# A change to a kernel

A Trainium2 kernel in Tile. Each change is traced through the code before it is run; then its result is given, and at the end why.

## The inputs

From the reference program:

~~~python
D_MODEL = 1024
BATCH = 1
SEQ = 1024
DEPTH = 1
CHUNK = 64
LEFT_CHUNKS = 8
BAND = (LEFT_CHUNKS + 1) * CHUNK
ATT_HEADS = 8
ATT_HEAD_DIM = 64
ATT_WIDTH = ATT_HEADS * ATT_HEAD_DIM
MAX_REL_DIST = 128
SGU_CHUNK = 128
SGU_GROUPS = 4
SGU_WIDTH = 512
SGU_GROUP_DIM = SGU_WIDTH // SGU_GROUPS
N_BRANCHES = 2
IN_WIDTH = 3 * ATT_WIDTH + 2 * SGU_WIDTH + N_BRANCHES * D_MODEL
D_FF = -(-(8 * D_MODEL) // (3 * 256)) * 256
EPS = 1e-6
kernel_name = "hybrid_chunk_attn_sgu_block"
_first_inputs = setup_inputs
_narrow_inputs = setup_inputs
~~~

The reference program's inputs, by name, type and shape:

~~~text
x: float32 [1, 1024, 1024]
norm_mix: float32 [1, 1024]
w_in: float32 [1, 1024, 4608]
att_rel_bias: float32 [1, 8, 257]
sgu_norm_gain: float32 [1, 512]
sgu_norm_bias: float32 [1, 512]
sgu_w: float32 [1, 4, 128, 128]
sgu_b: float32 [1, 4, 128]
w_br_att: float32 [1, 512, 1024]
w_br_sgu: float32 [1, 512, 1024]
b_gate: float32 [1, 2, 1024]
w_out: float32 [1, 1024, 1024]
norm_ffn: float32 [1, 1024]
w_ffn_in: float32 [1, 1024, 5632]
w_ffn_out: float32 [1, 2816, 1024]
norm_final: float32 [1024]
~~~

## The kernel

This version passes the check below. Parts that the changes do not touch are left out, as marked.

~~~python
from contextlib import ExitStack
from itertools import chain
import numpy as np
import concourse.bass as bass
import concourse.tile as tile
from concourse import mybir
from concourse._compat import with_exitstack
from concourse.masks import make_identity
F32 = mybir.dt.float32
F32R = mybir.dt.float32r
AF = mybir.ActivationFunctionType
OP = mybir.AluOpType
P = 128
D = 1024
S = 1024
KB = D // P
HALF = 512
NT = S // P
HEADS = 8
DH = 64
PAIRS = HEADS // 2
BANDT = 5
GROUPS = 4
DFF = 2816
FB = DFF // P
PARTS = 3
LAST = FB - 6 * PARTS
TAKE_F = (0, 2, 1, 2, 0, 2, 3, 2, 2, 4, 2, 1)
TAKE_G = (0, 2, 1, 1, 1, 3, 2, 2, 2, 2, 2, 1, 1, 1, 1, 1, 1, 2, 1, 1, 2, 0, 3)
EARLY = (0, 0, 0, 2, 2, 0, 0)
POOL_LO = (0, 2, 6)
SUMS = (0, 0, 1, 2, 2, 2, 0, 1, 3, 3, 1, 0, 1, 0, 0, 0, 0, 0, 0, 0)
LAZY = (0, 0, 1, 1, 1, 1, 1, 1, 1, 1, 1, 1, 1, 1, 1, 1, 1, 1, 1, 1)
TAKE = (2, 2, 1, 1, 1, 1, 1, 1, 1, 1, 1, 1, 1, 1, 1, 1, 1, 1, 1, 1)
LOW_G = ((0, 1, 1, 1, 0, 1, 0, 1, 1, 1, 0, 1, 0, 1, 1, 1, 0, 1, 0, 1, 1), (1, 0, 0, 0, 0, 1, 1, 0, 1, 0, 0, 1, 0, 0, 1, 0, 1, 1, 0, 0, 1))
SHARES = (((4, 5), (4, 4)), ((4, 3), (4, 4)), ((4, 3), (6, 4)), ((4, 4), (3, 3)))
WAKE = 18
SUM_AT, SPREAD_AT = 12, 8
EPS = 1e-6
NEG = -1e30
GELU_A = 0.044715
GELU_C = 0.7978845608028654
@with_exitstack
def encoder_block(ctx: ExitStack, tc: tile.TileContext, xT, w_in, w_v, w_vs, w_att, w_sgu, w_out,
                  w_ffn_in, w_ffn_out, rel, sgu_wT, sgu_rows, sgu_b, vecs, out):
    nc = tc.nc
    PSUM = bass.MemoryType.PSUM
    const = ctx.enter_context(tc.tile_pool(name="const", bufs=1))
    slots = ctx.enter_context(tc.tile_pool(name="slots", bufs=36))
    wpool = ctx.enter_context(tc.tile_pool(name="wpool", bufs=2))
    tmps = ctx.enter_context(tc.tile_pool(name="tmps", bufs=4))
    small = ctx.enter_context(tc.tile_pool(name="small", bufs=4))
    dram = ctx.enter_context(tc.tile_pool(name="dram", bufs=1, space=bass.MemoryType.DRAM))
    mixer = ctx.enter_context(ExitStack())
    more = mixer.enter_context(tc.tile_pool(name="more", bufs=4))
    ps_d = ctx.enter_context(tc.tile_pool(name="ps_d", bufs=2, space=PSUM))
    banks = ctx.enter_context(ExitStack())
    ps_w = banks.enter_context(tc.tile_pool(name="ps_w", bufs=1, space=PSUM))
    ctx.enter_context(tc.manual_schedule())
    def slot(name, shape=(P, S), dt=F32, pool=slots):
        return pool.tile(list(shape), dt, name=name, tag="slot")
    def tmp(name):
        return tmps.tile([P, HALF], F32, name=name, tag="tmp")
    halves = (slice(0, HALF), slice(HALF, S))
    psum = {"wide": ps_w, "dense": [(ps_d, "dense", 2)], "n": 0}
    def dense_ps(name):
        pools = psum["dense"]
        psum["n"] += 1
        pool, tag, bufs = pools[psum["n"] % len(pools)]
        return pool.tile([P, HALF], F32, name=name, tag=tag, bufs=bufs)
    def wide_ps(name, tag, shape=(P, S)):
        if psum["wide"] is None:
            return dense_ps(name)
        return psum["wide"].tile(list(shape), F32, name=name, tag=tag, bufs=1 + (tag == "v"))
    units = []
    def block(name, src, cols, keep=None, lo_engine=None):
        units.append(dict(name=name, src=src, cols=cols, keep=keep, lo_engine=lo_engine))
        return units[-1]
    state = {"dma": 0, "split": 0, "current": None, "due": None}
    def two_slots(name, pool=slots):
        return [slot(f"{name}_{part}", dt=F32R, pool=pool) for part in ("hi", "lo")]
    def hi_lo_slot(name):
        t = slot(name, (P, 2, HALF), F32R)
        return t[:, 0], t[:, 1]
    def weight_parts(name, pool=wpool):
        return [pool.tile([P, D], F32R, name=f"{name}_{part}", tag=part) for part in ("hi", "lo")]
    def dma_to(n):
        while state["dma"] < min(n, len(units)):
            u = units[state["dma"]]
            u["raw"] = wpool.tile([P, u["cols"]], F32, name=u["name"] + "_raw", tag="raw")
            nc.sync.dma_start(u["raw"], u["src"])
            state["dma"] += 1
# ... lines 93 to 105 left out
    def split_to(n):
        while state["split"] < min(n, len(units)):
            drain(state["current"] or split_unit(D))
    def split_some():
        if state["current"] is None and state["split"] < min(state["due"], len(units)):
            state["current"] = split_unit(HALF)
        if state["current"] is not None:
            next(state["current"], 0)
    def split_soon(n):
        if state["due"] is None:
            split_to(n)
        else:
            state["due"] = n
    def begin(u):
        n = units.index(u)
        split_to(n + 1)
        dma_to(n + 3)
        split_soon(n + 2)
    def split(dst, src, lo_engine=None):
        hi, lo = dst
        nc.scalar.copy(hi, src)
        (lo_engine or nc.gpsimd).tensor_tensor(out=lo, in0=src, in1=hi.bitcast(F32), op=OP.subtract)
    def passes(u, k, rhs):
        hi, lo = rhs
        wh, wl = u["hi"][:, k * P:(k + 1) * P], u["lo"][:, k * P:(k + 1) * P]
        return ((wh, hi), (wh, lo), (wl, hi))
    def half_unit(u, rhs, s, ps):
        kc = len(rhs)
        for k in range(kc):
            for i, (w, x) in enumerate(passes(u, k, rhs[k])):
                nc.tensor.matmul(ps, w, x[:, s], start=k == 0 and i == 0, stop=k == kc - 1 and i == 2)
                yield
    def put_low(low):
        engine, lo, src, hi = low.pop(0)
        engine.tensor_tensor(out=lo, in0=src, in1=hi, op=OP.subtract)
    def multiply(ps, weights, blocks, first):
        wh, wl = weights
        last = len(blocks) - 1
        for k, (hi, lo) in enumerate(blocks):
            ws = slice(k * P, (k + 1) * P)
            for n, (w, x) in enumerate(((wh, hi), (wh, lo), (wl, hi))):
                nc.tensor.matmul(ps, w[:, ws], x, start=first and k == 0 and n == 0, stop=k == last and n == 2,
                                 skip_group_check=True)
    pending = []
    def late_ops(keep, n=None):
        while len(pending) > keep and n != 0:
            if next(pending[0], 0) == 0:
                pending.pop(0)
            elif n is not None:
                n -= 1
    def dense(u, rhs, evac):
        begin(u)
        for half in range(2):
            ps = dense_ps(f"{u['name']}_{half}")
            s = slice(half * HALF, (half + 1) * HALF)
            late_ops(1)
            yield from half_unit(u, rhs, s, ps)
            if half:
                split_soon(units.index(u) + 3)
            ops = evac(half, s, ps)
            if ops is not None:
                pending.append(ops)
    def take(gen, n):
        for _ in range(n):
            if next(gen, 0) == 0:
                return
    def drain(*gens):
        for g in gens:
            for _ in g:
                pass
# ... lines 176 to 191 left out
    vec = const.tile([P, 40], F32, name="vec")
    nc.sync.dma_start(vec, vecs)
    g_mix, g_ffn, g_fin, b_gate = vec[:, 0:8], vec[:, 8:16], vec[:, 16:24], vec[:, 24:40]
    ident = const.tile([P, P], F32, name="ident")
    make_identity(nc, ident)
    ones = const.tile([P, 1], F32, name="ones")
    nc.gpsimd.memset(ones, 1.0)
    minus_half = const.tile([P, NT], F32, name="minus_half")
    nc.gpsimd.memset(minus_half, -0.5)
    def inverse_rms(name, ss, n):
        a = small.tile([P, n], F32, name=name + "_a", tag="rms_a")
        y = small.tile([P, n], F32, name=name + "_y", tag="rms_y")
        t = small.tile([P, n], F32, name=name + "_t", tag="rms_t")
        nc.vector.tensor_scalar(a, ss, 1.0 / D, EPS, op0=OP.mult, op1=OP.add)
        return newton(y, a, t)
    def newton(y, a, t):
        nc.gpsimd.tensor_tensor(out=y, in0=a, in1=minus_half[:, :a.shape[1]], op=OP.pow)
        nc.vector.scalar_tensor_tensor(t, y, -0.5, y, op0=OP.mult, op1=OP.mult)
        nc.vector.tensor_tensor(out=t, in0=t, in1=a, op=OP.mult)
        nc.vector.scalar_tensor_tensor(y, t, 1.5, y, op0=OP.add, op1=OP.mult)
        return y
    def sum_features(name, acc, n, tag="v"):
        ps = wide_ps(name, tag, (P, HALF if tag == "v" else S))
        for i in range(n):
            nc.tensor.matmul(ps[:, i:i + 1], acc[:, i * P:(i + 1) * P], ones, start=True, stop=True)
        return ps[:, :n]
    def spread(cols, ps, n):
        for i in range(n):
            nc.tensor.transpose(ps[:, i * P:(i + 1) * P], cols[:, i:i + 1].to_broadcast([P, P]), ident)
    xg = []
    acc = slot("acc")
    def load_x(k, parts=1):
        x.append(slot(f"x{k}"))
        xg.append((slot(f"xh{k}", dt=F32R), slot(f"xl{k}", dt=F32R)))
        for s in halves if parts == 2 else (slice(0, S),):
            nc.sync.dma_start(x[k][:, s], xT[k * P:(k + 1) * P, s])
            yield 1
            hi, lo = (part[:, s] for part in xg[k])
            nc.scalar.activation(hi, x[k][:, s], AF.Copy, scale=g_mix[:, k:k + 1])
            nc.vector.scalar_tensor_tensor(lo, x[k][:, s], g_mix[:, k:k + 1], hi.bitcast(F32),
                                           op0=OP.mult, op1=OP.subtract)
    def square_x(k):
        q = acc if k == 0 else slot(f"xq{k}")
        if k in POOL_SQUARES:
            nc.gpsimd.tensor_tensor(out=q, in0=x[k], in1=x[k], op=OP.mult)
        else:
            nc.scalar.activation(q, x[k], AF.Square)
        if k:
            nc.vector.tensor_tensor(out=acc, in0=acc, in1=q, op=OP.add)
    def load_first(c0, c1):
        s = slice(c0 * P, c1 * P)
        for u in (qw[0], kw[0]):
            if c0 == 0:
                for part in ("raw", "hi", "lo"):
                    u[part] = wpool.tile([P, D], F32 if part == "raw" else F32R, name=u["name"] + part, tag=part)
            nc.sync.dma_start(u["raw"][:, s], u["src"][:, s])
        yield 1
        for u in (qw[0], kw[0]):
            hi, lo, raw = (u[part][:, s] for part in ("hi", "lo", "raw"))
            nc.scalar.copy(hi, raw)
            nc.gpsimd.tensor_tensor(out=lo, in0=raw, in1=hi.bitcast(F32), op=OP.subtract)
    awake = wide_ps("awake", "s")[:, :P]
    warm = small.tile([P, 1], F32, name="warm", tag="warm", bufs=1)
    nc.scalar.activation(warm, ones, AF.Square)
    POOL_SQUARES = (2, 3)
# ... lines 257 to 274 left out
    for _ in range(WAKE):
# ... lines 276 to 283 left out
    def project(ps, pieces, t):
        for k in range(KB):
            u, i = pieces[k // 2], k % 2
            wh, wl = (u[part][:, i * HALF:(i + 1) * HALF] for part in ("hi", "lo"))
            hi, lo = (x[:, t * P:(t + 1) * P] for x in xg[k])
            for n, (a, b) in enumerate(((hi, wh), (hi, wl), (lo, wh))):
                nc.tensor.matmul(ps, a, b, start=k == 0 and n == 0, stop=k == KB - 1 and n == 2)
                yield
# ... lines 292 to 295 left out
    rstd_tok = const.tile([P, NT], F32, name="rstd_tok")
    def head_operands(j):
        return {n: slot(f"{n}{j}", dt=F32R) for n in ("qa", "qb", "ka", "kb", "kl")}
    def q_evac(o):
        def evac(half, s, ps):
            t = tmp("qt")
            nc.vector.scalar_tensor_tensor(t, ps, DH ** -0.5, rstd[:, s], op0=OP.mult, op1=OP.mult)
            yield 1
            nc.scalar.copy(o["qa"][:DH, s], t[:DH])
            yield 1
            nc.scalar.copy(o["qb"][DH:, s], t[DH:])
            yield 1
            nc.gpsimd.tensor_tensor(out=o["qa"][DH:, s], in0=t[:DH], in1=o["qa"][:DH, s].bitcast(F32), op=OP.subtract)
            nc.gpsimd.tensor_tensor(out=o["qb"][:DH, s], in0=t[DH:], in1=o["qb"][DH:, s].bitcast(F32), op=OP.subtract)
        return evac
# ... lines 311 to 355 left out
    def load_bias(h):
        b = apool.tile([P, band], F32, name=f"bias{h}", tag="bias", bufs=3)
        nc.sync.dma_start(b[:, 3 * P:], rel[h])
        biases[h] = b
    def fill_bias(h):
        b = biases[h]
        nc.scalar.copy(b[:, :3 * P], b[:, 3 * P:3 * P + 1].to_broadcast([P, 3 * P]))
        nc.gpsimd.memset(b[DH:, :64], NEG)
        nc.gpsimd.memset(b[:DH, band - 64:], NEG)
    steps = [(2 * j + n, (t + 4 * n) % NT) for j in range(PAIRS) for t in range(NT) for n in range(2)]
    live = {}
    def scores(i):
# ... lines 368 to 373 left out
        parts = 2 if nb == BANDT else 1
# ... lines 375 to 381 left out
        p = apool.tile([P, band], F32, name=f"p{i}", tag="p")
        low, tot, inv = (small.tile([P, 1], F32, name=f"{n}{i}", tag=n) for n in ("low", "tot", "inv"))
# ... lines 384 to 389 left out
    def exponents(i):
        e = live[i]
        nc.scalar.activation(e["p"], e["p"], AF.Exp, bias=e["low"], scale=-1.0, accum_out=e["tot"])
        nc.vector.reciprocal(e["inv"], e["tot"])
        nc.vector.tensor_scalar(e["p"], e["p"], e["inv"], None, op0=OP.mult)
    pairs = {}
    def turn(i):
# ... lines 397 to 402 left out
        if t % 2 == 0:
            pairs[h] = apool.tile([P, 2, band], F32R, name=f"pth{i}", tag="pth")
        hi = pairs[h][:, t % 2]
        lo = apool.tile([P, band], F32R, name=f"ptl{i}", tag="ptl")
# ... lines 407 to 413 left out
        hi, lo = e["pt"]
# ... lines 415 to 443 left out
    def put_values(i):
        h, t = steps[i]
        if t % 2 == 0:
            return
        ps = outs.pop(h)
        r = slice((h % 2) * DH, (h % 2) * DH + DH)
        dst = att[h // 2][r, (t - 1) * P:(t + 1) * P]
        low = apool.tile([P, 2 * P], F32, name=f"low{i}", tag="low", bufs=1)[:DH]
        nc.scalar.copy(low, ps[DH:])
        nc.vector.tensor_tensor(out=dst, in0=ps[:DH], in1=low, op=OP.add)
    def project_pair(j):
        qk[j] = head_operands(j)
        yield from dense(qw[j], xg, q_evac(qk[j]))
        yield from dense(kw[j], xg, k_evac(qk[j]))
    def gelu_ops(x):
        a = tmp("gelu")
        def cubic():
            nc.scalar.activation(a, x, AF.Square)
            yield 1
            nc.vector.tensor_scalar(a, a, GELU_A, 1.0, op0=OP.mult, op1=OP.add)
            yield 1
            nc.gpsimd.tensor_tensor(out=a, in0=a, in1=x, op=OP.mult)
            yield 1
            yield 1
        def rest(dst):
            nc.scalar.activation(a, a, AF.Tanh, scale=GELU_C)
            yield 1
            nc.vector.scalar_tensor_tensor(dst, a, 1.0, x, op0=OP.add, op1=OP.mult)
            yield 1
        return cubic, rest
    gu = []
    def project_u(g):
        def evac(half, s, ps):
            if half == 0:
                gu.append(slot(f"gu{g}", pool=more if g < 2 else slots))
            x = tmp("ux")
            nc.vector.tensor_tensor(out=x, in0=ps, in1=rstd[:, s], op=OP.mult)
            yield 1
            cubic, rest = gelu_ops(x)
            yield from cubic()
            yield from rest(gu[g][:, s])
        yield from dense(uw[g], xg, evac)
    early = {}
    def early_gate(b):
        def evac(half, s, ps):
            if half == 0:
                early[b] = slot(f"early{b}", pool=more if b else slots)
            nc.vector.tensor_tensor(out=early[b][:, s], in0=ps, in1=rstd[:, s], op=OP.mult)
            if b:
                gate_of_first(b, s)
        return evac
    def gate_of_first(b, s):
        gate = early[b][:, s]
        nc.scalar.activation(gate, gate, AF.Sigmoid, bias=b_gate[:, KB * b:KB * b + 1])
    with tc.tile_pool(name="apool", bufs=2) as apool:
# ... lines 499 to 542 left out
    late = mixer.enter_context(tc.tile_pool(name="late", bufs=6))
    psum.update(dense=[(ps_d, "dense", 2)] * 2 + [(ps_w, "v", 2)] * 2, n=-1)
    vh = []
    rows = slot("rows", (P, 2, HALF))
# ... lines 547 to 550 left out
    def gate_values():
# ... lines 552 to 556 left out
        agg = small.tile([P, NT, 2], F32, name="agg", tag="agg", bufs=1)
        scale = small.tile([P, NT], F32, name="lnr", tag="lnr", bufs=1)
        rest = {}
        def gelu_end(t):
            y = vh[t // 2][:, t % 2]
            drain(rest.pop(t)(y))
            stats = small.tile([P, 6], F32, name=f"stats{t}", tag="stats")
            nc.vector.bn_stats(stats, y)
            nc.vector.bn_aggr(agg[:, t], stats)
        def deviations(t0, n):
            a, s = (small.tile([P, n], F32, name=f"ln{x}{t0}", tag=f"ln{x}") for x in "as")
            r = scale[:, t0:t0 + n]
            nc.vector.tensor_scalar(a, agg[:, t0:t0 + n, 1], 0.25, EPS, op0=OP.mult, op1=OP.add)
            newton(r, a, s)
            nc.vector.tensor_scalar(r, r, 0.5, None, op0=OP.mult)
        def normalize(t):
            y = vh[t // 2][:, t % 2]
            nc.vector.scalar_tensor_tensor(y, y, agg[:, t, 0:1], rows[:, 0], op0=OP.subtract, op1=OP.mult)
            nc.vector.scalar_tensor_tensor(y, y, scale[:, t:t + 1], rows[:, 1], op0=OP.mult, op1=OP.add)
# ... lines 576 to 602 left out
    def mix_positions(g):
        pair = sgu[g] = two_slots(f"sgu{g}")
        mp = wide_ps(f"mix{g}", "st"[g % 2], (P, NT, P))
        for t in range(NT):
            nc.tensor.matmul(mp[:, t], vh[t // 2][:, t % 2, g * P:(g + 1) * P], mix[:, 0, g], start=True, stop=True)
        for half in range(2):
            s = slice(half * HALF, (half + 1) * HALF)
            m = tmp("mixed")
            nc.vector.tensor_tensor(out=m.rearrange("p (n t) -> p n t", n=4), in0=mp[:, 4 * half:4 * half + 4],
                                    in1=mix[:, 1, g][:, None, :].to_broadcast([P, 4, P]), op=OP.add)
            nc.vector.scalar_tensor_tensor(m, m, 0.5, gu[g][:, s], op0=OP.mult, op1=OP.mult)
            split([d[:, s] for d in pair], m)
    branch = {(b, half): [] for b in range(2) for half in range(2)}
    def of_branch(b, half, j):
        return branch[b, half][j // 2][:, j % 2]
    first_half = [None] * KB
    def split_merged(js):
        for j in js:
            if first_half[j - j % 2] is None:
                tiles = [slot(f"merged{part}{j}", (P, 2, HALF), F32R) for part in ("hi", "lo")]
                for n in range(2):
                    first_half[j - j % 2 + n] = [t[:, n] for t in tiles]
            nc.scalar.copy(first_half[j][0], of_branch(0, 0, j))
        yield 1
        for j in js:
            hi, lo = first_half[j]
            nc.vector.tensor_tensor(out=lo, in0=of_branch(0, 0, j), in1=hi.bitcast(F32), op=OP.subtract)
    def branch_evac(b, j):
        def evac(half, s, ps):
            if j % 2 == 0:
                branch[b, half].append(slot(f"br{b}_{half}_{j}", (P, 2, HALF)))
            dst = of_branch(b, half, j)
            if j:
                nc.scalar.copy(dst, ps)
            else:
                nc.vector.tensor_tensor(out=dst, in0=ps, in1=early[b][:, s], op=OP.mult)
                if b:
                    sum_ = of_branch(0, half, 0)
                    nc.gpsimd.tensor_tensor(out=sum_, in0=sum_, in1=dst, op=OP.add)
        return evac
    right_m, xn, low_m = {}, [], []
    def at(k, half):
        return xn[k][half] if k == KB - 1 else xn[k][:, halves[half]]
    def put_m(name, k, src, tiles, n, engine=nc.vector):
        hi, lo = (t[:, n] for t in tiles)
        right_m.setdefault(name, []).append((hi, lo))
        nc.scalar.copy(hi, src)
        low_m.append((engine, lo, src, hi.bitcast(F32)))
        if len(low_m) > 1:
            put_low(low_m)
    def minus(dst, a, b):
        nc.vector.tensor_tensor(out=dst, in0=a, in1=b, op=OP.subtract)
    def gate_operands():
        raw, tiles = [], None
# ... lines 657 to 659 left out
        def norm(k, s):
            last = k == KB - 1
            dst = tmp("xn7")[:, :] if last and s == halves[1] else raw[k][:, s]
            nc.vector.scalar_tensor_tensor(dst, raw[k][:, s], g_mix[:, k:k + 1], rstd[:, s], op0=OP.mult, op1=OP.mult)
            return dst
# ... lines 665 to 721 left out
        for n, _ in enumerate(dense(bw[0, j], attT, branch_evac(0, j))):
# ... lines 723 to 732 left out
    ps_f = ctx.enter_context(tc.tile_pool(name="ps_f", bufs=6, space=PSUM))
# ... lines 734 to 741 left out
    def load_gate(b, j, half=None):
        if j < KB:
            src = w_in[12 + KB * b + j]
            if b:
                raws_m[b, j, half] = places[:, half]
                nc.sync.dma_start(raws_m[b, j, half], src[:, halves[half]])
            else:
                t = wpool.tile([P, D], F32, name=f"wg{b}_{j}", tag="raw")
                nc.sync.dma_start(t, src)
                raws_m[b, j, 0], raws_m[b, j, 1] = (t[:, s] for s in halves)
    def prepare_m(n):
        while state_m["next"] < min(n, len(order_m)):
# ... lines 754 to 757 left out
            a11, a12, a21, a22 = (raws_m.get((b, j, half)) for b in range(2) for half in range(2))
            def combine(dst, op, x, y):
                nc.vector.tensor_tensor(out=dst, in0=x, in1=y, op=op)
                return dst
            if p == "6":
                live_m[j]["s3"] = combine(late.tile([P, HALF], F32, name=f"s3_{j}", tag="s3", bufs=1), OP.subtract, a11, a21)
# ... lines 764 to 776 left out
    def product_m(i):
        p, j = order_m[i]
        e = live_m[j]
        name, first = (f"p{p}", True) if p in "12" else bank_of[p]
        if first:
            e[name] = dense_ps(f"m{name}_{j}")
        multiply(e[name], [x[:, i % 2 * HALF:(i % 2 + 1) * HALF] for x in parts_m[i // 2]], right_m[moving[p]], first)
    def collect_m(i):
        p, j = order_m[i]
        e = live_m[j]
        def gate(b, x, src):
            nc.scalar.activation(x, src, AF.Sigmoid, bias=b_gate[:, KB * b + j:KB * b + j + 1])
        def op(engine, out, x, y, op):
            engine.tensor_tensor(out=out, in0=x, in1=y, op=op)
        vector, pool = nc.vector, nc.gpsimd if j < KB - 1 else nc.vector
        def whole():
            js = {2: (0, 1), 3: (2, 3), 5: (4, 5), 6: (6,), 7: (7,)}.get(j, ())
            if js:
                yield 1
                yield from split_merged(js)
                for n in js:
                    yield 1
                    dst = of_branch(0, int(n > 3), n % 4)
                    pool.tensor_tensor(out=dst, in0=of_branch(0, 1, n), in1=dst, op=OP.subtract)
        if p == "1":
            e["s"] = of_branch(1, j - 1, 0) if j < 3 else late.tile([P, HALF], F32, name=f"p1_{j}", tag="p1", bufs=1)
# ... lines 803 to 842 left out
        for n, _ in enumerate(dense(bw[1, j], sgu, branch_evac(1, j))):
# ... lines 844 to 855 left out
    def load_w(j):
        pool = wpool if j in (0, 2) else fpool if j in (4, 6) else None
        raws_w[j] = slot(f"wo{j}") if pool is None else pool.tile([P, D], F32, name=f"wo{j}", tag="raw")
        nc.sync.dma_start(raws_w[j], w_out[j])
    def combine_w(r):
        (a11, a12), (a21, a22) = ([raws_w[2 * r + row][:, s] for s in halves] for row in range(2))
        kept_w[r] = slot(f"wo_s{r}", (P, 2, HALF))
        s1, s4 = (kept_w[r][:, n] for n in range(2))
        minus_w[r] = combine(f"wo_s3_{r}", OP.subtract, a11, a21)
        yield 1
        nc.vector.tensor_tensor(out=s1, in0=a21, in1=a22, op=OP.add)
        yield 1
        minus(a11, s1, a11)
        yield 1
        minus(s4, a12, a11)
        yield 1
# ... lines 872 to 887 left out
    def operands_w():
        low, tiles = [], {}
        def put_w(name, k, src):
            if k % 2 == 0:
                tiles[name] = [slot(f"{name}w{x}{k}", (P, 2, HALF), F32R) for x in "hl"]
            hi, lo = (t[:, k % 2] for t in tiles[name])
            right_w.setdefault(name, []).append((hi, lo))
            nc.scalar.copy(hi, src)
            low.append((nc.gpsimd if k == 2 and name != "t2" else nc.vector, lo, src, hi.bitcast(F32)))
            if len(low) > 1:
                put_low(low)
        def m(half, k):
            return of_branch(0, half, k)
        for k in range(4):
            t2 = late.tile([P, HALF], F32, name=f"t2_{k}", tag="s3", bufs=1) if k == 0 else tmp(f"t2_{k}")
# ... lines 903 to 913 left out
    for i, (p, j) in enumerate(order_m):
# ... lines 915 to 923 left out
        for g in pending[:]:
            if next(g, 0) == 0:
                pending.remove(g)
        g = collect_m(i)
        if next(g, 0):
            pending.append(g)
        take(ending, (4, 3, 3, 3, 2, 2)[i] if i < 6 else 0)
    while pending:
        for g in pending[:]:
            if next(g, 0) == 0:
                pending.remove(g)
    mixer.close()
    ffn = ctx.enter_context(ExitStack())
    fpool = ffn.enter_context(tc.tile_pool(name="fpool", bufs=2))
    def ftmp(name):
        return fpool.tile([P, HALF], F32, name=name, tag="ftmp", bufs=6)
    h = []
    h_dram = dram.tile([KB, P, S], F32, name="h_dram")
    act_dram = dram.tile([FB, P, S], F32, name="act_dram")
    def add_squares(acc, x, first, engine):
        if first:
            nc.scalar.activation(acc, x, AF.Square)
            return
        q = tmp("sq")[:, :x.shape[1]]
        nc.scalar.activation(q, x, AF.Square)
        engine.tensor_tensor(out=acc, in0=acc, in1=q, op=OP.add)
    def residual(j):
        if j < KB:
            h.append(slot(f"h{j}"))
            nc.sync.dma_start(h[j], xT[j * P:(j + 1) * P, :])
    def operand(name):
        return [[slot(f"{name}{part}{i}", (P, 2, HALF), F32R) for i in range(2)] for part in "hl"]
    def put(name, k, src, lo_engine):
        split([x[k // 2][:, k % 2] for x in right[name]], src, lo_engine)
    right = {}
    exact = [slot(f"exact{i}", (P, 2, HALF)) for i in range(KB // 2)]
    def normed(k, s, bc, dst):
        nc.vector.scalar_tensor_tensor(dst, h[k][:, s], g_ffn[:, k:k + 1], bc, op0=OP.mult, op1=OP.mult)
    AHEAD = 4
    order = [("1", 0)] + [x for f in range(1, AHEAD) for x in (("1", f), ("2", f - 1))] + [("2", AHEAD - 1)]
    for f in range(FB):
        order += [("5", f)] * (f == 0 or f >= AHEAD) + [("6", f), ("3", f), ("7", f)]
        if f + 1 < AHEAD:
            order += [("5", f + 1), ("4", f)]
        elif f + 1 < FB:
            order += [("1", f + 1), ("4", f), ("2", f + 1)]
        else:
            order += [("4", f)]
    raws, sums, parts, state_f = {}, {}, {}, {"next": 0}
    def load_raw(f, i):
        name = f"f{'gu'[i]}{f}"
        pool = (fpool, wpool)[i if f < 2 else 1 - f % 2]
        t = slot(name) if 2 <= f < AHEAD else pool.tile([P, D], F32, name=name, tag="raw")
        nc.sync.dma_start(t, w_ffn_in[i * FB + f])
        raws.setdefault(f, []).append(t)
    def load_pair(f):
        if f < FB:
            load_raw(f, 0)
            load_raw(f, 1)
    def combine(name, op, x, y):
        t = fpool.tile([P, HALF], F32, name=name, tag="sum", bufs=3)
        nc.vector.tensor_tensor(out=t, in0=x, in1=y, op=op)
        return t
    def prepare_to(n):
        while state_f["next"] < min(n, len(order)):
            i = state_f["next"]
            p, f = order[i]
            if i % 2 == 0:
                parts[i // 2] = weight_parts(f"w{i}", (fpool, fpool, wpool, wpool)[i // 2 % 4])
            (g0, g1), (u0, u1) = ((x[:, :HALF], x[:, HALF:]) for x in (raws[f][0], raws[f][-1]))
            if p == "5":
                src = sums["s1"] = combine(f"s1_{f}", OP.add, u0, u1)
            elif p == "6":
                src = sums["s2"] = combine(f"s2_{f}", OP.subtract, sums["s1"], g0)
            elif p == "3":
                src = combine(f"s4_{f}", OP.subtract, g1, sums["s2"])
            elif p == "7":
                src = combine(f"s3_{f}", OP.subtract, g0, u0)
            else:
                src = {"1": g0, "2": g1, "4": u1}[p]
            c = slice(i % 2 * HALF, (i % 2 + 1) * HALF)
            split([x[:, c] for x in parts[i // 2]], src)
            if (p, f) == ("7", 1):
                load_pair(5)
            if p == "4" and (f == 1 or f > 3):
                load_pair(4 if f == 1 else f + 2)
            state_f["next"] += 1
    acc = [ftmp("acc0"), ftmp("acc1")]
    right_w.update(b11=first_half[:4], b21=first_half[4:])
    lazy = []
    def finish_row(j, half, first=False, last=False):
# ... lines 1015 to 1017 left out
        else:
            q = tmp("sq")
            nc.scalar.activation(q, x, AF.Square)
            if last:
                do_lazy(99)
            lazy.append(lambda: (nc.vector if last else nc.gpsimd).tensor_tensor(out=acc[half], in0=acc[half], in1=q, op=OP.add))
            if last:
                do_lazy(99)
        if half:
            nc.sync.dma_start(h_dram[j], h[j])
    def do_lazy(n):
        for _ in range(min(n, len(lazy))):
            lazy.pop(0)()
    def add_to(j, half, x, engine=nc.vector):
        dst = h[j][:, halves[half]]
        engine.tensor_tensor(out=dst, in0=dst, in1=x, op=OP.add)
    def collect_w(i):
# ... lines 1035 to 1037 left out
        if p == "1":
            x = ftmp(f"p1w{r}")
            nc.scalar.copy(x, ps)
            for row, half in ((1, 0), (0, 1), (1, 1)):
                lazy.append(lambda j=2 * r + row, half=half: add_to(j, half, x, nc.gpsimd))
        elif p == "2":
            add_to(2 * r, 0, ps)
            finish_row(2 * r, 0, r == 0)
        elif p == "6":
            add_to(2 * r, 1, ps)
        elif p == "7":
            add_to(2 * r + 1, 1, ps)
        elif p == "4":
            add_to(2 * r + 1, 0, ps)
            finish_row(2 * r + 1, 0, last=r == 3)
        elif p == "5":
            add_to(2 * r + 1, 1, ps)
            finish_row(2 * r + 1, 1, r == 0)
# ... lines 1056 to 1064 left out
    def first_operands(k):
        if k % 4 == 0:
            right[("b11", "b21")[k // 4]] = operand(("b11", "b21")[k // 4])
        blk = exact[k // 2][:, k % 2]
        normed(k, halves[0], bc, blk)
        put(("b11", "b21")[k // 4], k % 4, blk, nc.gpsimd if k in POOL_LO else nc.vector)
    AHEAD_W = [3] * 14 + [5] * 14
    combining = chain(*(combine_w(r) for r in range(4)))
    STAGE = order_w.index(("5", 0))
    for i, (p, r) in enumerate(order_w):
# ... lines 1075 to 1083 left out
        if n == 3:
            for f in range(AHEAD):
                load_raw(f, 0)
        if n == 6:
# ... lines 1088 to 1095 left out
        if n == 1:
            ps2 = dense_ps("bc2_0")
            spread(cols, ps2, 4)
            bc = ftmp("bc")
            nc.scalar.copy(bc, ps2)
        collect_w(i)
        take(combining, SUMS[i] if i < 20 else 0)
        do_lazy(LAZY[i] if i < 20 else 1)
        take(others_w, TAKE[i] if i < 20 else 9)
        for k in ((), (0,), (1,), (2,), (3,), (4,), (5,), (6, 7))[n] if n >= 0 else ():
            first_operands(k)
    live = {}
    def product(i):
        p, f = order[i]
        e = live.setdefault(f, {})
        name, first = bank_of[p]
        if first:
            e[name] = dense_ps(f"{name}_{f}")
        multiply(e[name], [x[:, i % 2 * HALF:(i % 2 + 1) * HALF] for x in parts[i // 2]],
                 [[x[k // 2][:, k % 2] for x in right[moving[p]]] for k in range(4)], first)
        if i % 2:
            del parts[i // 2]
    def store_act(f, half, x):
        nc.sync.dma_start(act_dram[f][:, halves[half]], x)
    def collect(i):
        p, f = order[i]
        e = live[f]
        if p == "1":
            if f < 2:
                e["sg"] = [ftmp(f"p1_{f}"), ftmp(f"g0_{f}")]
            else:
                t = slot(f"sg{f}", (P, 2, HALF))
                e["sg"] = [t[:, 0], t[:, 1]]
            nc.scalar.copy(e["sg"][0], e["c1"])
        elif p == "2":
            nc.scalar.activation(e["sg"][1], e["c1"], AF.Silu)
        elif p == "5":
            e["p15"] = ftmp(f"p15_{f}")
            nc.scalar.copy(e["p15"], e["c3"])
            nc.gpsimd.tensor_tensor(out=e["p15"], in0=e["p15"], in1=e["sg"][0], op=OP.add)
        elif p == "6":
            e["g"] = tmp(f"g{f}")
            nc.vector.tensor_tensor(out=e["g"], in0=e["c2"], in1=e["sg"][0], op=OP.add)
        elif p == "3":
            nc.vector.tensor_tensor(out=e["g"], in0=e["c3"], in1=e["g"], op=OP.add)
            nc.scalar.activation(e["g"], e["g"], AF.Silu)
        elif p == "7":
            u = tmp(f"u1_{f}")
            nc.vector.tensor_tensor(out=u, in0=e["c2"], in1=e["p15"], op=OP.add)
            nc.vector.tensor_tensor(out=u, in0=u, in1=e["g"], op=OP.mult)
            store_act(f, 1, u)
        else:
            u = tmp(f"u0_{f}")
            nc.vector.tensor_tensor(out=u, in0=e["c2"], in1=e["sg"][0], op=OP.add)
            nc.vector.tensor_tensor(out=u, in0=u, in1=e["sg"][1], op=OP.mult)
            store_act(f, 0, u)
            del live[f]
    b12, t12, b22 = [], [], []
    def at(tiles, k):
        return tiles[k // 2][:, k % 2]
    def fill(tiles, name):
        tiles.extend(slot(f"{name}{i}", (P, 2, HALF)) for i in range(2))
    def other_operands(bc):
        low = []
        def put_later(name, k, src):
            hi, lo = (x[k // 2][:, k % 2] for x in right[name])
            nc.scalar.copy(hi, src)
            low.append((nc.vector if k % 2 else nc.gpsimd, lo, src, hi.bitcast(F32)))
            if len(low) > 1:
                put_low(low)
        fill(b12, "b12")
        fill(t12, "t12")
        right["t1"] = operand("t1")
        for k in range(4):
            normed(k, halves[1], bc, at(b12, k))
            nc.vector.tensor_tensor(out=at(t12, k), in0=at(b12, k), in1=at(exact, k), op=OP.subtract)
            put_later("t1", k, at(t12, k))
            yield 1
        fill(b22, "b22f")
        right["t2"] = operand("t2")
        for k in range(4):
            normed(4 + k, halves[1], bc, at(b22, k))
            nc.vector.tensor_tensor(out=at(t12, k), in0=at(b22, k), in1=at(t12, k), op=OP.subtract)
            put_later("t2", k, at(t12, k))
            yield 1
        right["b22"] = operand("b22")
        for k in range(4):
            put_later("b22", k, at(b22, k))
            yield 1
        for name, tiles, x, y in (("t3", b12, b22, b12), ("t4", exact[2:], exact[2:], t12)):
            right[name] = operand(name)
            for k in range(4):
                nc.vector.tensor_tensor(out=at(tiles, k), in0=at(x, k), in1=at(y, k), op=OP.subtract)
                put_later(name, k, at(tiles, k))
                yield 1
        put_low(low)
    others = iter(())
    last_pair = order.index(("4", FB - 2))
    for i in range(last_pair - 5):
        prepare_to(i + 4)
        product(i)
        collect(i)
        if i == 0:
            load_raw(2, 1)
            load_raw(3, 1)
            cols = inverse_rms("rms2_1", sum_features("ss2_1", acc[1], 4), 4)
        if i == 1:
            bc = dense_ps("bc2_1")
            spread(cols, bc, 4)
            others = other_operands(bc)
        take(others, TAKE_F[i] if i < len(TAKE_F) else 2)
    order_g = [(0, r, p) for p, r in (("1", 0), ("1", 1), ("1", 2), ("2", 0), ("1", 3), ("2", 1), ("2", 2), ("2", 3))]
    order_g += [(c, r, p) for c in range(PARTS) for r in range(4) for p in ("1652734" if c else "65734")]
    fo = [block(f"fo{j}", w_ffn_out[j][:, PARTS * 6 * P:], LAST * P, keep=hi_lo_slot,
                lo_engine=nc.vector if j == 1 else None) for j in range(KB)]
    staged, right_g, act = {}, {}, {}
    W3 = 3 * P
    def stage_act(f):
        staged[f] = slot(f"stage{f}")
        nc.sync.dma_start(staged[f], act_dram[f])
    def operands_g(c):
        low = []
        one, two = ([staged.pop(6 * c + 3 * i + k) for k in range(3)] for i in range(2))
        x = {n: [t[:, halves[h]] for t in ts] for n, ts, h in
             (("b11", one, 0), ("b12", one, 1), ("b21", two, 0), ("b22", two, 1))}
        x.update(t1=x["b11"], t2=x["b11"], t3=x["b12"], t4=x["b21"])
        sums = dict(t1=("b12", "b11"), t2=("b22", "t1"), t3=("b22", "b12"), t4=("b21", "t2"))
        n = 0
        for name in ("b11", "t1", "t2", "b21", "t3", "b22", "t4") if c else ("b11", "b21", "t1", "t2", "t3", "b22", "t4"):
            right_g[c, name] = []
            for k in range(3):
                src = x[name][k]
                if name in sums:
                    y, z = (x[m][k] for m in sums[name])
                    nc.vector.tensor_tensor(out=src, in0=y, in1=z, op=OP.subtract)
                hi, lo = hi_lo_slot(f"{name}_{c}_{k}")
                right_g[c, name].append((hi, lo))
                nc.scalar.copy(hi, src)
                low.append((nc.vector if LOW_G[min(c, 1)][n] else nc.gpsimd, lo, src, hi.bitcast(F32)))
                n += 1
                if len(low) > 1:
                    put_low(low)
                yield 1
        put_low(low)
    rows_g, parts_g, sums_g, state_g = {}, {}, {}, {"next": 0}
    def load_rows(n):
        c, r = n // 4, n % 4
        if c < PARTS:
            rows_g[c, r] = []
            for j in (2 * r, 2 * r + 1):
                t = slot(f"fo{c}_{j}") if r % 2 or n == 2 else wpool.tile([P, D], F32, name=f"fo{c}_{j}", tag="raw")
                nc.sync.dma_start(t[:, :2 * W3], w_ffn_out[j][:, c * 2 * W3:(c + 1) * 2 * W3])
                rows_g[c, r].append(t)
    def prepare_g(n):
        while state_g["next"] < min(n, len(order_g)):
            i = state_g["next"]
            c, r, p = order_g[i]
            s_g = sums_g.setdefault(r, {})
            (a11, a12), (a21, a22) = ((t[:, :W3], t[:, W3:2 * W3]) for t in rows_g[c, r])
            def combine(name, op, x, y):
                t = tmp(f"{name}_{i}")[:, :W3]
                nc.vector.tensor_tensor(out=t, in0=x, in1=y, op=op)
                return t
            if p == "6":
                s_g["s1"] = combine("s1", OP.add, a21, a22)
                src = s_g["s2"] = combine("s2", OP.subtract, s_g["s1"], a11)
            elif p == "3":
                src = combine("s4", OP.subtract, a12, s_g["s2"])
            elif p == "7":
                src = combine("s3", OP.subtract, a11, a21)
            else:
                src = {"1": a11, "2": a12, "4": a22, "5": s_g.get("s1")}[p]
            t = wpool.tile([P, D], F32R, name=f"g{i}", tag=("hi", "lo")[i % 2])
            parts_g[i] = t[:, :W3], t[:, HALF:HALF + W3]
            split(parts_g[i], src)
            if p == "4":
                load_rows(4 * c + r + 2 if c else {0: 4, 3: 5}.get(r, 4 * PARTS))
            state_g["next"] += 1
    banks_g = {}
    def product_g(i):
        c, r, p = order_g[i]
        name, first = bank_of[p]
        if first:
            banks_g[name, r] = dense_ps(f"{name}_{c}_{r}")
        multiply(banks_g[name, r], parts_g.pop(i), right_g[c, moving[p]], first)
    def collect_g(i):
        c, r, p = order_g[i]
        if p == "1" and c == 0:
            nc.scalar.copy(first_g[:, r], banks_g["c1", r])
            return
        name, row, half = {"1": ("c1", None, None), "2": ("c1", 0, 0), "5": ("c3", 1, 1), "3": ("c3", 0, 1),
                           "6": ("c2", 0, 1), "7": ("c2", 1, 1), "4": ("c2", 1, 0)}[p]
        dst = first_g[:, r] if p == "1" else h[2 * r + row][:, halves[half]]
        nc.vector.tensor_tensor(out=dst, in0=dst, in1=banks_g[name, r], op=OP.add)
        if p == "4" and c == PARTS - 1:
            for row, half in ((0, 1), (1, 1), (1, 0)):
                dst = h[2 * r + row][:, halves[half]]
                nc.gpsimd.tensor_tensor(out=dst, in0=dst, in1=first_g[:, r], op=OP.add)
    def split_act(f):
        act[f] = two_slots(f"act{f}")
        split(act[f], staged.pop(f), nc.vector)
    coming = iter(())
    for i in range(last_pair - 5, len(order)):
        f = i - last_pair + 5
        if f < 6:
            stage_act(f)
        if order[i] == ("5", FB - 1):
            coming = operands_g(0)
            load_rows(0)
            load_rows(1)
            load_rows(2)
        prepare_to(i + 5)
        product(i)
        collect(i)
        take(coming, 2 if order[i] in (("5", FB - 1), ("6", FB - 1), ("3", FB - 1)) else 1)
        if order[i] == ("6", FB - 1):
            prepare_g(1)
            load_rows(3)
        if order[i] == ("7", FB - 1):
            prepare_g(3)
            product_g(0)
    prepare_g(4)
    ffn.close()
    gpool = ctx.enter_context(tc.tile_pool(name="gpool", bufs=1))
    h_all = gpool.tile([P, KB, S], F32, name="h_all", tag="h")
    h = [h_all[:, j] for j in range(KB)]
    first_g = gpool.tile([P, 4, HALF], F32, name="first_g", tag="first")
    for j in range(0, KB, 2):
        nc.sync.dma_start(h_all[:, j:j + 2], h_dram[j:j + 2].rearrange("k p t -> p k t"))
    later = [i for i in range(8) if order_g[i][2] == "2"]
    for i, (c, r, p) in enumerate(order_g):
        n = i - 28 * c
        prepare_g(i + 4)
        if i:
            product_g(i)
        if i not in later:
            collect_g(i)
        if n == i and 12 <= i < 16:
            collect_g(later[i - 12])
        f = n - (5 if c else 8)
        if 0 <= f < 6 and 6 * (c + 1) + f < FB:
            stage_act(6 * (c + 1) + f)
        if c + 1 < PARTS:
            if n == (12 if c else 14):
                coming = operands_g(c + 1)
        elif n in (12, 15, 18, 21):
            split_act(6 * PARTS + (n - 12) // 3)
        take(coming, TAKE_G[i] if i < len(TAKE_G) else 1)
        if i == len(order_g) - 4:
            split_to(units.index(fo[0]) + 1)
    act = [act[f] for f in range(6 * PARTS, FB)]
    acc = slot("acc3")
    begin(fo[0])
    token_parts = ((0, 512), (512, 768), (768, 1024))
    squares = {}
    def finish(i):
# ... lines 1352 to 1362 left out
        spread(cols, ps, n)
        rstd = tmp(f"rstd3_{i}")[:, :b - a]
        nc.scalar.copy(rstd, ps)
        yield 1
        for j in range(KB):
            pool = j % 3 == 2
            (nc.gpsimd if pool else nc.vector).tensor_tensor(
                out=h[j][:, s], in0=h[j][:, s], in1=rstd if pool else ps, op=OP.mult)
            if j in (0, 2, 5, 7):
                j0 = {0: 0, 2: 1, 5: 3, 7: 6}[j]
                rows = out[j0 * P:(j + 1) * P, s]
                nc.sync.dma_start(rows.rearrange("(k p) t -> p k t", p=P), h_all[:, j0:j + 1, s])
            yield 1
    end = iter(())
# ... lines 1377 to 1394 left out
def _blocks(w):
    k, n = w.shape[0] // P, w.shape[1] // P
    return np.ascontiguousarray(w.reshape(k, P, n, P).transpose(2, 1, 0, 3).reshape(n, P, k * P))
def _pieces(w):
    return np.ascontiguousarray(w.reshape(4, 2, P, HALF).transpose(0, 2, 1, 3).reshape(4, P, 2 * HALF))
def kernel(**inputs):
# ... lines 1401 to 1424 left out
    aps = {n[3:]: nc.dram_tensor(n, v.shape, mybir.dt.from_np(v.dtype), kind="ExternalInput").ap()
           for n, v in arrays.items()}
    out = nc.dram_tensor("out", (D, S), F32, kind="ExternalOutput").ap()
# ... lines 1428 to 1432 left out
~~~

## The check

Each version is built for the chip and then run in the instruction-level simulator with its race detector on. The run must end, and the outputs must be finite and agree with the reference within bounds. A version can fail by a data race, a semaphore race, a deadlock, NaN or inf, wrong values, a read of memory that it has not written, or a refusal by the build. The simulator fills memory that was never written with NaN and refuses most reads of bytes that still belong to an earlier tile. Tile gives a tile its slot at its first write; tiles of one tag take their slots in the order in which the code first writes them, while other ready work may be reordered; a deadlock over slots is found when the kernel is built.

## Change 1, to the kernel above

~~~diff
--- before.py
+++ after.py
@@ -29,6 +29,8 @@
 TAKE_G = (0, 2, 1, 1, 1, 3, 2, 2, 2, 2, 2, 1, 1, 1, 1, 1, 1, 2, 1, 1, 2, 0, 3)
 EARLY = (0, 0, 0, 2, 2, 0, 0)
 POOL_LO = (0, 2, 6)
+VECTOR_LO = "1247"
+MAKE_FROM = 18
 SUMS = (0, 0, 1, 2, 2, 2, 0, 1, 3, 3, 1, 0, 1, 0, 0, 0, 0, 0, 0, 0)
 LAZY = (0, 0, 1, 1, 1, 1, 1, 1, 1, 1, 1, 1, 1, 1, 1, 1, 1, 1, 1, 1)
 TAKE = (2, 2, 1, 1, 1, 1, 1, 1, 1, 1, 1, 1, 1, 1, 1, 1, 1, 1, 1, 1)
@@ -969,7 +971,7 @@
             order += [("1", f + 1), ("4", f), ("2", f + 1)]
         else:
             order += [("4", f)]
-    raws, sums, parts, state_f = {}, {}, {}, {"next": 0}
+    raws, sums, parts, state_f, low_f = {}, {}, {}, {"next": 0}, []
     def load_raw(f, i):
         name = f"f{'gu'[i]}{f}"
         pool = (fpool, wpool)[i if f < 2 else 1 - f % 2]
@@ -1002,7 +1004,14 @@
             else:
                 src = {"1": g0, "2": g1, "4": u1}[p]
             c = slice(i % 2 * HALF, (i % 2 + 1) * HALF)
-            split([x[:, c] for x in parts[i // 2]], src)
+            hi, lo = (x[:, c] for x in parts[i // 2])
+            nc.scalar.copy(hi, src)
+            while low_f:
+                put_low(low_f)
+            if f >= AHEAD and p in VECTOR_LO and i < len(order) - 1:
+                low_f.append((nc.vector, lo, src, hi.bitcast(F32)))
+            else:
+                nc.gpsimd.tensor_tensor(out=lo, in0=src, in1=hi.bitcast(F32), op=OP.subtract)
             if (p, f) == ("7", 1):
                 load_pair(5)
             if p == "4" and (f == 1 or f > 3):
@@ -1131,8 +1140,7 @@
             nc.scalar.activation(e["sg"][1], e["c1"], AF.Silu)
         elif p == "5":
             e["p15"] = ftmp(f"p15_{f}")
-            nc.scalar.copy(e["p15"], e["c3"])
-            nc.gpsimd.tensor_tensor(out=e["p15"], in0=e["p15"], in1=e["sg"][0], op=OP.add)
+            nc.vector.tensor_tensor(out=e["p15"], in0=e["c3"], in1=e["sg"][0], op=OP.add)
         elif p == "6":
             e["g"] = tmp(f"g{f}")
             nc.vector.tensor_tensor(out=e["g"], in0=e["c2"], in1=e["sg"][0], op=OP.add)
@@ -1189,7 +1197,47 @@
                 put_later(name, k, at(tiles, k))
                 yield 1
         put_low(low)
+    order_g = [(0, r, p) for p, r in (("1", 0), ("1", 1), ("1", 2), ("2", 0), ("1", 3), ("2", 1), ("2", 2), ("2", 3))]
+    order_g += [(c, r, p) for c in range(PARTS) for r in range(4) for p in ("1652734" if c else "65734")]
+    W3 = 3 * P
+    g_dram = dram.tile([len(order_g), P, 2 * W3], F32, name="g_dram")
+    def weights_g():
+        late_lo = []
+        def finish_lo():
+            for n, t, src in late_lo:
+                nc.vector.tensor_tensor(out=t[:, W3:2 * W3], in0=src, in1=t[:, :W3].bitcast(F32), op=OP.subtract)
+                nc.sync.dma_start(g_dram[n], t[:, :2 * W3].bitcast(F32))
+            late_lo.clear()
+        for c in range(PARTS):
+            for r in range(4):
+                rows = [slot(f"fo{c}_{j}") for j in (2 * r, 2 * r + 1)]
+                for t, j in zip(rows, (2 * r, 2 * r + 1)):
+                    nc.sync.dma_start(t[:, :2 * W3], w_ffn_out[j][:, c * 2 * W3:(c + 1) * 2 * W3])
+                yield 1
+                yield 1
+                (a11, a12), (a21, a22) = ((t[:, :W3], t[:, W3:2 * W3]) for t in rows)
+                kept = slot(f"gs{c}_{r}", (P, 2, HALF))
+                s1, s3 = (kept[:, n, :W3] for n in range(2))
+                for p in "1725634":
+                    if p == "7":
+                        nc.vector.tensor_tensor(out=s3, in0=a11, in1=a21, op=OP.subtract)
+                    elif p == "5":
+                        nc.vector.tensor_tensor(out=s1, in0=a21, in1=a22, op=OP.add)
+                    elif p == "6":
+                        nc.vector.tensor_tensor(out=a11, in0=s1, in1=a11, op=OP.subtract)
+                    elif p == "3":
+                        nc.vector.tensor_tensor(out=a12, in0=a12, in1=a11, op=OP.subtract)
+                    src = {"1": a11, "2": a12, "4": a22, "5": s1, "6": a11, "7": s3, "3": a12}[p]
+                    n = order_g.index((c, r, p))
+                    t = slot(f"g{n}", dt=F32R)
+                    nc.scalar.copy(t[:, :W3], src)
+                    finish_lo()
+                    late_lo.append((n, t, src))
+                    yield 1
+                finish_lo()
+                yield 1
     others = iter(())
+    making = weights_g()
     last_pair = order.index(("4", FB - 2))
     for i in range(last_pair - 5):
         prepare_to(i + 4)
@@ -1204,12 +1252,12 @@
             spread(cols, bc, 4)
             others = other_operands(bc)
         take(others, TAKE_F[i] if i < len(TAKE_F) else 2)
-    order_g = [(0, r, p) for p, r in (("1", 0), ("1", 1), ("1", 2), ("2", 0), ("1", 3), ("2", 1), ("2", 2), ("2", 3))]
-    order_g += [(c, r, p) for c in range(PARTS) for r in range(4) for p in ("1652734" if c else "65734")]
+        if i >= MAKE_FROM:
+            take(making, 1)
+    drain(making)
     fo = [block(f"fo{j}", w_ffn_out[j][:, PARTS * 6 * P:], LAST * P, keep=hi_lo_slot,
                 lo_engine=nc.vector if j == 1 else None) for j in range(KB)]
     staged, right_g, act = {}, {}, {}
-    W3 = 3 * P
     def stage_act(f):
         staged[f] = slot(f"stage{f}")
         nc.sync.dma_start(staged[f], act_dram[f])
@@ -1237,39 +1285,13 @@
                     put_low(low)
                 yield 1
         put_low(low)
-    rows_g, parts_g, sums_g, state_g = {}, {}, {}, {"next": 0}
-    def load_rows(n):
-        c, r = n // 4, n % 4
-        if c < PARTS:
-            rows_g[c, r] = []
-            for j in (2 * r, 2 * r + 1):
-                t = slot(f"fo{c}_{j}") if r % 2 or n == 2 else wpool.tile([P, D], F32, name=f"fo{c}_{j}", tag="raw")
-                nc.sync.dma_start(t[:, :2 * W3], w_ffn_out[j][:, c * 2 * W3:(c + 1) * 2 * W3])
-                rows_g[c, r].append(t)
+    parts_g, state_g = {}, {"next": 0}
     def prepare_g(n):
         while state_g["next"] < min(n, len(order_g)):
             i = state_g["next"]
-            c, r, p = order_g[i]
-            s_g = sums_g.setdefault(r, {})
-            (a11, a12), (a21, a22) = ((t[:, :W3], t[:, W3:2 * W3]) for t in rows_g[c, r])
-            def combine(name, op, x, y):
-                t = tmp(f"{name}_{i}")[:, :W3]
-                nc.vector.tensor_tensor(out=t, in0=x, in1=y, op=op)
-                return t
-            if p == "6":
-                s_g["s1"] = combine("s1", OP.add, a21, a22)
-                src = s_g["s2"] = combine("s2", OP.subtract, s_g["s1"], a11)
-            elif p == "3":
-                src = combine("s4", OP.subtract, a12, s_g["s2"])
-            elif p == "7":
-                src = combine("s3", OP.subtract, a11, a21)
-            else:
-                src = {"1": a11, "2": a12, "4": a22, "5": s_g.get("s1")}[p]
-            t = wpool.tile([P, D], F32R, name=f"g{i}", tag=("hi", "lo")[i % 2])
-            parts_g[i] = t[:, :W3], t[:, HALF:HALF + W3]
-            split(parts_g[i], src)
-            if p == "4":
-                load_rows(4 * c + r + 2 if c else {0: 4, 3: 5}.get(r, 4 * PARTS))
+            t = wpool.tile([P, D], F32R, name=f"g{i}", tag=("raw", "hi", "lo")[i % 3])
+            nc.sync.dma_start(t[:, :2 * W3].bitcast(F32), g_dram[i])
+            parts_g[i] = t[:, :W3], t[:, W3:2 * W3]
             state_g["next"] += 1
     banks_g = {}
     def product_g(i):
@@ -1301,16 +1323,12 @@
             stage_act(f)
         if order[i] == ("5", FB - 1):
             coming = operands_g(0)
-            load_rows(0)
-            load_rows(1)
-            load_rows(2)
         prepare_to(i + 5)
         product(i)
         collect(i)
         take(coming, 2 if order[i] in (("5", FB - 1), ("6", FB - 1), ("3", FB - 1)) else 1)
         if order[i] == ("6", FB - 1):
             prepare_g(1)
-            load_rows(3)
         if order[i] == ("7", FB - 1):
             prepare_g(3)
             product_g(0)
@@ -1325,7 +1343,7 @@
     later = [i for i in range(8) if order_g[i][2] == "2"]
     for i, (c, r, p) in enumerate(order_g):
         n = i - 28 * c
-        prepare_g(i + 4)
+        prepare_g(i + 6)
         if i:
             product_g(i)
         if i not in later:
~~~

### Trace

1. The diff, hunk by hunk.
 - Constants `VECTOR_LO = "1247"` and `MAKE_FROM = 18`.
 - `low_f` list added beside `raws`.
 - `prepare_to`: hi copy, flush of `low_f`, then the lo subtract either deferred to vector or done at once on gpsimd. It touches wpool/fpool `hi`, `lo`, `raw` and `sum`.
 - `collect` p "5": one vector add from bank `c3` replaces a copy and a Pool add.
 - `order_g` and `W3` move up. `g_dram` [n, 128, 768] F32 and the generator `weights_g` are new, using tag `slot`.
 - Main loop: `take(making, 1)` from i = 18, then `drain(making)`.
 - `load_rows`, `rows_g` and `sums_g` go. `prepare_g` becomes a DMA from `g_dram` into wpool tags raw/hi/lo by i % 3.
 - Calls of `load_rows` go, and `prepare_g(i + 4)` becomes `i + 6`.

2. Is a deferred lo always written before its product? `order` has 7 × 22 = 154 entries. The main loop runs `prepare_to(i + 4)`, so i+3 is the newest and only its lo can be deferred; `product(i)` reads lo i, flushed by a later prepare. The tail uses i + 5. The last entry 153 is ("4", 21): `i < len(order) - 1` is false, so it flushes the ("7", 21) lo and uses gpsimd itself. Nothing remains in `low_f`.

3. Are deferred sources overwritten? "7" uses s3 in tag `sum`, bufs 3. The sequence per f is s1, s2, s4, s3. s3 takes s1's slot, already read by "5" and "6". s3's own slot is next taken by s4 of f+1, long after ("1", f+1) or ("4", f) flushed it. "1" and "2" read raws[f+1], flushed by the next entry.

4. "4" is different. Its src is u1 of `raws[f]`, and directly afterwards `load_pair(f + 2)` runs. For f = 4: fg6 and fu6 go to wpool raw (2 buffers), held by fg4 and fu4. fg4 is finished after ("7", 4). fu4 still has the deferred vector subtract, written in the code after the DMA's first write of fu6. Does that wait close a cycle? The sync queue stops at fu6 until that subtract ends. The subtract comes in the next `prepare_to`, for ("2", 5), behind the scalar copy of g1 from raws[5], which was loaded at ("7", 1) (for later f, at ("4", f-1)). In between stand `product(i)`, `collect(i)` for i = ("3", 4), and one step of `making`. The "3" collect adds into an existing `e["g"]` and stores nothing. One `making` step may place a DMA behind fu6, but nothing after that DMA in the same step uses it. So vector reaches the subtract without anything queued behind fu6; the wait is one-way and fu6 follows. It needs that vector and scalar go on while sync waits. This is the first tight place.

5. Slot count, tag `slot`, 36 buffers. `others` has 20 yields; TAKE_F sums to 21 by i = 11, so it is finished. Seven `right` operands × 4 = 28 stay live. At i = 18: sg2, sg3, fu2, fg3, fu3 give 33 (fg2 finished with ("7", 2), prepared at i = 18). The rows add 2 = 35. At i = 20 entry 23 ("4", 2) frees fu2 and g for "1" takes one: 35. At i = 21 `kept` gets s3: 36. The g tile for "7" is then the 37th, and its `nc.scalar.copy` is written before `finish_lo()` ends the "1" tile.

6. Does the 37th deadlock? The scalar copy waits for a release. The "1" tile needs the vector subtract (src a11 and hi, both present) and its sync DMA; neither needs scalar's blocked copy. The sync queue at that point holds row loads and stores already satisfiable. So that tile is released and the copy proceeds. Later fu3, fg3 and sg2 go, and the steady state is 28 + 2 sg + 2 rows + kept + 2 g = 35, under 36.

7. Values in `weights_g`: order "1725634". "7": a11 − a21, from the original a11. "6" overwrites a11 with s1 − a11; the lo of "1" was emitted in the "7" step. "3" overwrites a12; the lo of "2" was emitted in the "5" step. The lo of "6" reads a11 after the "3" subtract, and a11 is not changed again. "4" is a22, intact. These equal the removed s2, s4, s3 and s1. The final `finish_lo()` covers the last one of each row pair.

8. Coverage: order_g has 8 + 20 + 28 + 28 = 84 entries; every (c, r, p) exists, with "1" and "2" of c = 0 in the head. Steps: 12 × 10 = 120 yields; i = 18 to 141 gives 124 takes, then a drain. All g_dram rows are written before `prepare_g(1)` in the code. Layout: hi 0:384, lo 384:768, read back by `t[:, :W3], t[:, W3:2 * W3]`; `multiply` uses 3 blocks of 128. The skill page on DMA says that one DMA reading another's write must wait on its semaphore; both go through the tile `g_dram`, so the access tracking sees that pair.

9. Does `prepare_g(i + 6)` overrun? Six buffers: g(i+5) takes the buffer of g(i−1), whose product is already written. At i = 0, `product_g(0)` was issued in the tail. Early ones: g0 and g3 take raw after fg20 and fu20, last read by the flush at ("2", 21). g1 and g2 take hi and lo of pair 74 (entries 148, 149), finished by i = 152. g4 and g5 use pair 75 (150, 151), also finished. These close.

10. At i = 80 `split_to` needs fo0_raw: the raw holders are g78 and g81, and product 78 is done. Whether `split_unit` also loads fo1_raw is in lines left out; even then it would wait only for product 81, which waits for no later DMA.

11. Legality. `nc.vector.tensor_tensor(out=e["p15"], in0=e["c3"], in1=e["sg"][0]...)` has one PSUM input, which is allowed, and a fresh SBUF output. Both new DMAs with `.bitcast(F32)` move F32 to F32, so no cast is requested on the sync queue. The matmul now reads F32R weights that a DMA placed; the hi and lo bits were rounded by scalar and vector writes to F32R beforehand, so values hold. Whether the builder objects to that producer, the Trainium skill does not say.

12. Weighing: races, values and coverage close. What remains is slot waiting where the release is written later in the code: fu(f+2) behind the deferred "4" subtract, and the 37th slot at i = 21 and again at i = 22. Both are acyclic per engine queue. The riskiest access is the fu6 load, closed by `while low_f: put_low(low_f)` in the next prepare, which depends on nothing behind that load. The forecast is a pass, with a build-time slot deadlock as the main alternative.

Verdict before the run: it passes the check (chance of passing: 60 in 100).

### Result

The version passed the check. It also gave the right result on a Trainium2 chip.

## Why change 1 passed

A near version read memory that it had not written, or went out of bounds:

~~~text
RuntimeError: Attempt to read data for sbuf tensor w152_lo_9744 (id: 1507) accessed memory that's potentially conflicting with
  - w144_lo_9594 (line 88, id: 1483)
~~~

From that version to this one:

~~~diff
--- before.py
+++ after.py
@@ -1009,5 +1009,5 @@
             while low_f:
                 put_low(low_f)
-            if f >= AHEAD and p in VECTOR_LO:
+            if f >= AHEAD and p in VECTOR_LO and i < len(order) - 1:
                 low_f.append((nc.vector, lo, src, hi.bitcast(F32)))
             else:
~~~

The weakest place is the end of `prepare_to`. A deferred lo is put into `low_f` and written only by `while low_f: put_low(low_f)` in the preparation of a later entry. `order` has 7 × 22 = 154 entries, so entry 153, ("4", 21), has none after it. Its "4" is in `VECTOR_LO` and 21 ≥ `AHEAD`. Only `i < len(order) - 1` sends its lo to the immediate `nc.gpsimd.tensor_tensor`, after the flush has written the lo of entry 152, ("7", 21).

The near version lacks that condition. The lo of entry 153 stays in the list, yet `product(153)` multiplies with it. Entries 152 and 153 share pair 76. Since 76 % 4 = 0, its tile `w152_lo` comes from `fpool`, whose two buffers last served pairs 72 and 73, so it takes the place of `w144_lo`. Columns 0:512 were written for entry 152; columns 512:1024 still hold bytes of the older tile. The message names this pair of tiles. That the read is the one of entry 153 follows from the code.

The deciding rule comes from the code: the list is emptied only by a following entry. The message confirms what happens without one. The passing version also gave the right result on the chip.

The trace in hindsight. The forecast was right. Step 2 decided it: it counts 154 entries, finds `i < len(order) - 1` false at 153, and concludes that nothing remains in `low_f`. 

Step 12 names the fu6 load as the riskiest access, whereas the near run broke at the last entry, which step 2 had already closed. The result settles the doubts over that load behind the deferred "4" subtract, over the 37th slot request in steps 5 and 6, and over the builder in step 11. Step 10 rested on the left-out `split_unit`.

To carry over. Where a change defers a write into a list that only the next loop entry empties, check the last entry: it must write at once, or something must flush the list before its reader.
